# A change to a kernel

A Trainium2 kernel in Tile. Each change is traced through the code before it is run; then its result is given, and at the end why.

## The inputs

From the reference program:

~~~python
D_MODEL = 2048
BATCH = 1
SEQ = 256
DEPTH = 2
CTX_LEN = 256
GRID_W = 64
N_MOD = 6
NORM_EPS = 1e-6
NEG_INF = -1e30
ATTN_HEAD_DIM = 128
ATTN_Q_HEADS = (D_MODEL // 2) // ATTN_HEAD_DIM
ATTN_KV_HEADS = max(1, ATTN_Q_HEADS // 4)
ATTN_GROUP = ATTN_Q_HEADS // ATTN_KV_HEADS
WINDOW = 128
ATTN_BLOCK = 128
ROPE_THETA = 10000.0
GDN_HEAD_DIM = 128
GDN_HEADS = (D_MODEL // 2) // GDN_HEAD_DIM
GDN_CONV = 5
DELTA_CHUNK = 64
N_DIR = 2
FOURIER_GROUPS = 8
FOURIER_GROUP_DIM = D_MODEL // FOURIER_GROUPS
FFN_HIDDEN = -(-(8 * D_MODEL) // (3 * 256)) * 256
ATTN_W = ATTN_Q_HEADS * ATTN_HEAD_DIM
KV_W = ATTN_KV_HEADS * ATTN_HEAD_DIM
GDN_W = GDN_HEADS * GDN_HEAD_DIM
IN_SPLITS = (ATTN_W, KV_W, KV_W, 3 * GDN_W, GDN_W, N_DIR * GDN_HEADS, N_DIR * GDN_HEADS)
IN_WIDTH = sum(IN_SPLITS)
IN_OFFSETS = tuple(int(o) for o in np.cumsum(IN_SPLITS)[:-1])
MIX_WIDTH = ATTN_W + GDN_W
kernel_name = 'hybrid_swa_gdn_fourier_dit_trunk'
~~~

## The kernel

This version passes the check below. Parts that the changes do not touch are left out, as marked.

~~~python
import math
from contextlib import ExitStack
import numpy as np
import concourse.bass as bass
import concourse.tile as tile
from concourse import mybir
from concourse._compat import with_exitstack
F32 = mybir.dt.float32
F32R = mybir.dt.float32r
BF16 = mybir.dt.bfloat16
AF = mybir.ActivationFunctionType
ALU = mybir.AluOpType
AX = mybir.AxisListType
P = 128
D = 2048
KC = D // P
SEQ = 256
HID = 5632
NJ = HID // 512
JA = 6
EPS = 1e-6
HD = 128
NEG = -1.0e30
SQ = HD ** -0.5
AHEAD = 1
YS = 0.65
# ... lines 27 to 30 left out
YSUB = 1.5
MAN = []
MSHARE = 1.0
MRATE = 0.75
WHO = "ddppdd" + "dgdgpd" * 4 + "dg"
PRE = 4
SK_EV = 2
SK_M = 2
SK_P = 3
def ada_split():
    return [(m, k) for k in range(KC) for m in range(2)], WHO
@with_exitstack
def trunk(ctx: ExitStack, tc: tile.TileContext, a: dict, dbg=None, stop=None):
# ... lines 44 to 46 left out
    sb = ctx.enter_context(tc.tile_pool(name="sb", bufs=1))
    ps = ctx.enter_context(tc.tile_pool(name="ps", bufs=1, space=bass.MemoryType.PSUM))
    dr = ctx.enter_context(tc.tile_pool(name="dr", bufs=2, space=bass.MemoryType.DRAM))
    uid = [0]
    def T(shape, tag, bufs, dt=F32):
        uid[0] += 1
        return sb.tile(list(shape), dt, tag=tag, bufs=bufs, name=f"{tag}_{uid[0]}")
    def C(shape, name, dt=F32):
        return sb.tile(list(shape), dt, tag=name, bufs=1, name=name)
    def big(shape, dt=F32):
        return T(shape, "S16", 4, dt)
    def t4(shape, dt=F32):
        return T(shape, "T4", 3, dt)
    def kch(shape, dt=F32):
        return T(shape, "KCH", 2, dt)
    def ktok(shape, dt=F32):
        return T(shape, "KTOK", 2, dt)
    def vtok(shape, dt=F32):
        return T(shape, "VTOK", 2, dt)
    def zt(shape, dt=F32):
        return T(shape, "ZT", 2, dt)
    def at(shape, dt=F32):
        return T(shape, "A", 1, dt)
    def qch(shape, dt=F32):
        return T(shape, "QCH", 2, dt)
    def e2(shape, dt=F32):
        return T(shape, "E2", 3, dt)
    def c2(shape, dt=F32):
        return T(shape, "C2", 3, dt)
    def acc():
        uid[0] += 1
        return ps.tile([P, 512], F32, tag="acc", bufs=4, name=f"acc_{uid[0]}")
    def sm():
        uid[0] += 1
        return ps.tile([P, 512], F32, tag="sm", bufs=4, name=f"sm_{uid[0]}")
    clock = [0.0]
    def mm(out, l, r, start, stop):
        clock[0] += max(64, int(np.prod(r.shape[1:]))) * (4 if r.dtype == F32 else 1) / 2400.0
        nc.tensor.matmul(out, l, r, start=start, stop=stop)
    def col(n):
        return T([P, 8], "col", 12)[:, 0:n]
    V = nc.vector
    S = nc.scalar
    def split(hi, lo, src):
        S.activation(hi, src, AF.Copy)
        V.tensor_sub(lo, src, hi.bitcast(F32))
# ... lines 93 to 95 left out
    seq = []
    def load_w(src, n=1024):
        if not seq and not ahead:
            return load_w1(src, n)
        while seq and len(ahead) < 1 + AHEAD:
            ahead.append(load_w1(seq.pop(0)))
        return ahead.pop(0)
    def load_w1(src, n=1024):
        raw = T([P, 1024], "raw", 3)
        nc.sync.dma_start(raw[:, :n], src)
# ... lines 106 to 119 left out
    ident = C([P, P], "ident")
# ... lines 121 to 128 left out
    nc.gpsimd.memset(ones, 1.0)
    epsc = C([P, 1], "epsc")
    nc.gpsimd.memset(epsc, EPS)
    tri = C([P, 2, P], "tri")
    nc.gpsimd.dma_start(tri, a["k_tri"])
    maskd = []
    for d in range(2):
# ... lines 136 to 142 left out
    rowhl = C([36, 512], "rowhl", F32R)
    V.tensor_scalar_mul(rowhl, sel32.rearrange("p q f -> p (q f)"), 0.0)
    mc = C([P, 2, 6, KC], "mc")
    mk = C([P, KC, 2, 2], "mk")
    bada = C([P, 2, 6, KC], "bada")
    nc.gpsimd.dma_start(bada, a["b_ada"])
    gains = C([P, 4, 2, KC], "gains")
    nc.gpsimd.dma_start(gains, a["gains"])
    wconv = C([P, 24, 5], "wconv")
    nc.gpsimd.dma_start(wconv, a["w_conv"])
    off16 = C([P, 2, 32], "off16")
    nc.gpsimd.dma_start(off16, a["k_off16"])
    dy = dr.tile([2, 2, 8, 4, 32, 32], F32, tag="dy", name="dy", bufs=1)
    zero = T([P, 512], "C2", 3)
# ... lines 157 to 162 left out
    nc.gpsimd.dma_start(gnorm, a["gnorm"])
    def bcast_cols(dst, cols):
        n = len(cols)
        for q in range(0, n, 4):
            p = sm()
            m = min(4, n - q)
            for i in range(m):
                mm(p[:, i * P:(i + 1) * P], cols[q + i].to_broadcast([P, P]), ident, True, True)
            S.activation(dst(q, m), p[:, 0:m * P], AF.Copy)
    S.activation(c2c, c2c, AF.Silu)
    cb = C([P, 2, 1024], "cb")
    ccb = [ktok([P, 1024]) for _ in range(2)]
    bcast_cols(lambda q, m: cb.rearrange("p h f -> p (h f)")[:, q * P:(q + m) * P],
               [c2c[:, k, 0:1] for k in range(KC)])
    bcast_cols(lambda q, m: ccb[q // 8][:, (q % 8) * P:(q % 8 + m) * P],
               [c2c[:, k, 1:2] for k in range(KC)])
    def ada_dot(w, rows, dst, junk):
        V.scalar_tensor_tensor(out=junk, in0=w, scalar=1.0, in1=rows, op0=ALU.mult,
                               op1=ALU.mult, accum_out=dst)
# ... lines 182 to 196 left out
    order, who = ada_split()
    ada_it = ada_units()
    ada_n = [0]
    def bg(n):
        for _ in range(n):
            if ada_n[0] < 320:
                next(ada_it)
                ada_n[0] += 1
    def ada_until(mods):
        bg(max(0, 32 * mods - ada_n[0]))
    def rstd(ssq, n, dim):
        r = col(n)
        v = col(n)
        V.tensor_scalar(v, ssq, 1.0 / dim, EPS, ALU.mult, ALU.add)
        S.activation(r, v, AF.Sqrt)
        V.reciprocal(r, r)
        q = col(n)
        V.tensor_tensor(out=q, in0=r, in1=r, op=ALU.mult)
        V.tensor_tensor(out=q, in0=q, in1=v, op=ALU.mult)
        V.tensor_scalar(q, q, -0.5, 1.5, ALU.mult, ALU.add)
        V.tensor_tensor(out=r, in0=r, in1=q, op=ALU.mult)
        return r
    aacc = T([P, KC, 2, 2, 2], "K1", 3)
    nc.gpsimd.memset(aacc, 0.0)
    nraw = [0]
    def sraw():
        tag = ("araw", "OG", "ZT")[nraw[0] % 3]
        nraw[0] += 1
        return T([P, 1024], tag, 2)
    n_of, cnt = [], {}
    for w_ in who:
        n_of.append(cnt.setdefault(w_ == "p", 0))
        cnt[w_ == "p"] += 1
    def ada_strip(i):
# ... lines 231 to 237 left out
                    mm(p[:, 0:2], raw[:, kk * P:(kk + 1) * P], c2c[:, h * 8 + kk, :],
                       h == 0 and kk == 0, h == 1 and kk == 7)
            return lambda: V.tensor_copy(aacc[:, k, m, :, 0], p[:, 0:2])
        pacc = T([P, 4], "pacc", 8) if who[i] == "g" else None
        for h in range(2):
            raw = sraw()
            nc.sync.dma_start(raw, a["ada_d"][n_of[i], h])
# ... lines 245 to 264 left out
        src = (xt, ct)[i // 2][:, i % 2]
        nc.sync.dma_start(src, (a["x"], a["ctx"])[i // 2][i % 2])
        S.activation(kch([P, D], BF16), src, AF.Square, accum_out=ssq[:, i:i + 1])
    r0 = rstd(ssq, 4, D)
    dg = [T([P, 2, P], "K1", 3) for _ in range(2)]
    for i in range(4):
        V.tensor_scalar_mul(dg[i // 2][:, i % 2], ident, r0[:, i:i + 1])
    xnT = [f([P, 2, 512]) for f in (t4, t4, t4, at, kch, kch, vtok, vtok)]
    for k in range(KC):
        p = sm()
        for i, src in enumerate((ct, xt)):
            for t in range(2):
                mm(p[:, i * 256 + t * 128: i * 256 + t * 128 + 128], src[:, t, k * P:(k + 1) * P],
                   dg[1 - i][:, t], True, True)
        S.activation(xnT[k // 2][:, k % 2], p, AF.Copy)
    hT = [[big([P, KC, SEQ], F32R) for _ in range(2)] for _ in range(2)]
    sc1 = C([P, KC, 2], "sc1")
    def mod_h(scale, shift, src, hi, lo, eng=V):
        S.activation(hi, src, AF.Identity, scale=scale, bias=shift)
        tmp = T([P, 256], "K1", 3)
        eng.tensor_scalar(tmp, src, scale, shift, ALU.mult, ALU.add)
        eng.tensor_sub(lo, tmp, hi.bitcast(F32))
    def mm3(out, w, wsl, s, k, first, last, off):
        wh, wl = w
        o = out[:, off:off + 256]
        mm(o, wh[:, wsl], hT[s][0][:, k, :], first, False)
        mm(o, wl[:, wsl], hT[s][0][:, k, :], False, False)
        mm(o, wh[:, wsl], hT[s][1][:, k, :], False, last)
    def mm3w(out, w, wsl, k, first, last):
        mm3(out, w, wsl, 1, k, first, False, 0)
        mm3(out, w, wsl, 0, k, False, last, 256)
    p0 = [acc() for _ in range(4)]
    p0q = sm()
    pab = sm()
    def mod_k(k):
        V.tensor_tensor(out=mk[:, k], in0=aacc[:, k, :, :, 0], in1=aacc[:, k, :, :, 1], op=ALU.add)
        V.tensor_tensor(out=mk[:, k], in0=mk[:, k], in1=bada[:, 0, 0:2, k:k + 1].to_broadcast([P, 2, 2]), op=ALU.add)
        V.tensor_scalar(sc1[:, k], mk[:, k, 1], 1.0, gains[:, 0, 0, k:k + 1], ALU.add, ALU.mult)
        for s in range(2):
            mod_h(sc1[:, k, s:s + 1], mk[:, k, 0, s:s + 1], xnT[k // 2][:, k % 2, (1 - s) * 256:(2 - s) * 256],
                  hT[s][0][:, k], hT[s][1][:, k], nc.gpsimd)
    wk = {}
    def proj_k(k):
        w = wk.pop(k)
        for b in range(4):
            mm3w(p0[b], w, slice(b * P, (b + 1) * P), k, k == 0, k == KC - 1)
        mm3(p0q, w, slice(4 * P, 5 * P), 0, k, k == 0, False, 0)
        mm3(p0q, w, slice(5 * P, 6 * P), 0, k, False, k == KC - 1, 256)
        mm3w(pab[0:32], w, slice(6 * P, 6 * P + 32), k, k == 0, k == KC - 1)
# ... lines 314 to 336 left out
        V.tensor_tensor(out=l, in0=x, in1=l, op=ALU.subtract)
        V.tensor_scalar(l, l, -1e-3, 1e-3, ALU.max, ALU.min)
        V.scalar_tensor_tensor(out=y, in0=l, scalar=1.0, in1=y, op0=ALU.add, op1=ALU.mult)
# ... lines 340 to 347 left out
    V.tensor_tensor(out=zz[:, 0], in0=pv[:, :, 0:16],
                    in1=smallr[:, 0:1, :].to_broadcast([P, 4, 16]), op=ALU.add)
# ... lines 350 to 352 left out
    V.tensor_tensor(out=za, in0=za, in1=zz, op=ALU.min)
    za = exp_fine(za, [P, 2, 4, 16])
    S.activation(za, za, AF.Ln, bias=1.0)
    V.scalar_tensor_tensor(out=zz, in0=zz, scalar=0.0, in1=za, op0=ALU.max, op1=ALU.add)
    ea = exp_fine(smallr[:, 1, :], [P, 16])
    gg = C([P, 4, 8, 2], "gg")
    V.scalar_tensor_tensor(out=gg.rearrange("p c h d -> p c (h d)"), in0=zz[:, 0], scalar=-1.0,
                           in1=ea.unsqueeze(1).to_broadcast([P, 4, 16]), op0=ALU.mult, op1=ALU.mult)
    gc = C([P, 4, 8, 2], "gc")
    gl = C([P, 4, 8, 2], "gl")
    lbmg = C([P, 4, 8, 2], "lbmg")
    egc = C([P, 4, 8, 2], "egc")
    egl = C([P, 4, 8, 2], "egl")
    pgc = sm()
    for d in range(2):
        gd = T([P, 32], "gd", 2)
        V.tensor_copy(gd.rearrange("p (c h) -> p c h", c=4), gg[:, :, :, d])
# ... lines 370 to 373 left out
    V.scalar_tensor_tensor(out=lbmg.rearrange("p c h d -> p c (h d)"), in0=zz[:, 1], scalar=-1.0,
                           in1=gc.rearrange("p c h d -> p c (h d)"), op0=ALU.mult, op1=ALU.subtract)
    S.activation(egc, gc, AF.Exp)
    S.activation(egl, gl, AF.Exp)
    def conv_silu(p, blk, dst, n):
        ca = c2([P, n, 256])
        pv = p[:, 0:n * 256].rearrange("p (s t) -> p s t", s=n)
        S.activation(ca, pv, AF.Copy, scale=wconv[:, blk, 2:3])
        for j in (0, 1, 3, 4):
            o = j - 2
            lo, hi = max(0, -o), min(256, 256 - o)
            V.scalar_tensor_tensor(out=ca[:, :, lo:hi], in0=pv[:, :, lo + o:hi + o],
                                   scalar=wconv[:, blk, j:j + 1], in1=ca[:, :, lo:hi],
                                   op0=ALU.mult, op1=ALU.add)
        S.activation(dst, ca.rearrange("p s t -> p (s t)"), AF.Silu)
    ogdn = [None, None]
    heads = {}
    def gdn_alloc(g):
        heads[g] = dict(K=kch([P, 2, 512]), Kt=ktok([P, 2, 4, HD]), Vt=vtok([P, 2, 4, HD]), Q=qch([P, 2, 256]),
                        lk=T([P, 2, 4], "lk", 2), lq=T([P, 2, 2], "lq", 2))
        return heads[g]
    def turn(dst, src, tok_mul=None):
        p = sm()
        for c in range(4):
            nc.tensor.transpose(p[:, c * P:(c + 1) * P], src[:, c * P:(c + 1) * P], ident)
        S.activation(dst.rearrange("p c d -> p (c d)"), p, AF.Copy)
    def fin_k(H, g, hh, p):
        conv_silu(p, 8 + 2 * g + hh, H["K"][:, hh], 2)
        yield 6
        turn(H["Kt"][:, hh], H["K"][:, hh])
        sq = e2([P, 4, HD])
        V.tensor_tensor(out=sq, in0=H["Kt"][:, hh], in1=H["Kt"][:, hh], op=ALU.mult)
        V.tensor_reduce(out=H["lk"][:, hh], in_=sq, op=ALU.add, axis=AX.X)
    def fin_v(H, g, hh, p):
        vc = e2([P, 512])
        conv_silu(p, 16 + 2 * g + hh, vc, 2)
        yield 6
        turn(H["Vt"][:, hh], vc)
    def fin_q(H, g, hh, p):
        conv_silu(p, 2 * g + hh, H["Q"][:, hh], 1)
        yield 5
        sq = T([P, 256], "K1", 3)
        V.tensor_tensor(out=sq, in0=H["Q"][:, hh], in1=H["Q"][:, hh], op=ALU.mult)
        yield 2
        pq = sm()
        for c in range(2):
            mm(pq[:, c:c + 1], sq[:, c * P:(c + 1) * P], ones[:, 0:1], True, True)
        V.tensor_copy(H["lq"][:, hh], pq[:, 0:2])
    todo = []
    done = set()
    def add(gen, name=None):
        todo.append([gen, clock[0], name])
    def step():
        for t in list(todo):
            if t[1] <= clock[0]:
                d = next(t[0], None)
                if d is None:
                    todo.remove(t)
                    done.add(t[2])
                else:
                    t[1] = clock[0] + d * YS
    def drain(name=None):
        while todo and (name is None or name not in done):
            clock[0] = max(clock[0], min(t[1] for t in todo))
            step()
    def gdn_proj(g):
        if g >= 2:
            drain(f"core{g - 2}")
        H = gdn_alloc(g)
        for fin, base, n in ((fin_k, 8, 2), (fin_v, 16, 2), (fin_q, 0, 1)):
            for hh in range(2):
                p = acc()
                for hf in range(2):
                    w = load_w(a["w_gdn"][base + 2 * g + hh, hf])
                    for kk in range(8):
                        k = hf * 8 + kk
                        sl = slice(kk * P, (kk + 1) * P)
                        if n == 2:
                            mm3w(p, w, sl, k, k == 0, k == KC - 1)
                        else:
                            mm3(p, w, sl, 0, k, k == 0, k == KC - 1, 0)
                        step()
                add(fin(H, g, hh, p), f"fin{g}")
        add(gdn_core(g), f"core{g}")
    def bl(i, n=32):
        return slice(n * i, n * i + n)
    def gdn_core(g):
        yield 12
        while g > 0 and f"core{g - 1}" not in done:
            yield 1
        H = heads[g]
        K, Kt, Vt, Q = H["K"], H["Kt"], H["Vt"], H["Q"]
        hs = slice(2 * g, 2 * g + 2)
        gs = T([P, 128], "gsc", 2)
        off = [0]
        def sc_(*shape):
            n = int(np.prod(shape))
            v = gs[:, off[0]:off[0] + n]
            off[0] += n
            if len(shape) == 2:
                return v.rearrange("p (c h) -> p c h", c=shape[0])
            return v.rearrange("p (c h d) -> p c h d", c=shape[0], h=shape[1])
        lk, rk = sc_(4, 2), sc_(4, 2)
        lq, rq, nk, so2 = sc_(2, 2), sc_(2, 2), sc_(2, 2), sc_(2, 2)
        R, B, dvs, ner = sc_(4, 2, 2), sc_(4, 2, 2), sc_(4, 2, 2), sc_(4, 2, 2)
        so1 = sc_(2, 2, 2)
        S.activation(lk, H["lk"].rearrange("p h c -> p c h"), AF.Ln, bias=epsc)
        S.activation(lq, H["lq"].rearrange("p h c -> p c h"), AF.Ln, bias=epsc)
        S.activation(rk, lk, AF.Exp, scale=-0.5)
        S.activation(nk, lk[:, 2:4], AF.Exp, scale=0.5)
        S.activation(rq, lq, AF.Exp, scale=-0.5)
# ... lines 485 to 491 left out
        V.tensor_tensor(out=so2, in0=nk, in1=rq, op=ALU.mult)
# ... lines 493 to 496 left out
        V.tensor_tensor(out=dvs, in0=B, in1=gl[:, :, hs, :], op=ALU.add)
# ... lines 498 to 503 left out
        Z = [zt([P, 4, 2, P]) for _ in range(2)]
        Zv = [Z[d].rearrange("p c h f -> p (c h) f") for d in range(2)]
        A = at([P, 2, 2, 2, P])
        for hh in range(2):
# ... lines 508 to 515 left out
            for d in range(2):
# ... lines 517 to 521 left out
                E = e2([P, 4, P])
# ... lines 523 to 525 left out
                V.tensor_tensor(out=A[:, d, hh], in0=E[:, 2:4], in1=pk[:, 0:256].rearrange("p (c f) -> p c f", c=2),
                                op=ALU.mult)
                yield 2.4
        Zc = c2([P, 2, 8, 32])
        Zd1 = T([P, 8, 32], "K1", 3)
        for b in range(4):
            V.tensor_copy(Zc[bl(b), 0], Zv[0][bl(b), :, bl(b)])
            V.tensor_copy(Zd1[bl(b)], Zv[1][bl(b), :, bl(b)])
        V.transpose(Zc[:, 1].rearrange("p e f -> p (e f)"), Zd1.rearrange("p e f -> p (e f)"))
        dz = dr.tile([2, 8, 4, 32, 32], F32, tag="dz", name=f"dz{g}")
        S.dma_start(dz.rearrange("d e b r c -> (b r) (d e) c"), Zc.rearrange("p d e c -> p (d e) c"))
        YZ = t4([P, 3, 16, 16])
        Y2, Zi = YZ[:, 0:2], YZ[:, 2]
        Yf = Y2[:, 0].rearrange("p r c -> p (r c)")
        nc.gpsimd.memset(Yf, 0.0)
        nc.gpsimd.memset(Yf[:, 0:256:17], 1.0)
        Zm = t4([P, 2, 8, 32])
        V.tensor_tensor(out=Zm[:, 0], in0=Zc[:, 0], in1=off16[:, 0:1, :].to_broadcast([P, 8, 32]), op=ALU.mult)
        V.tensor_tensor(out=Zm[:, 1], in0=Zd1, in1=off16[:, 1:2, :].to_broadcast([P, 8, 32]), op=ALU.mult)
        yield LD1
        for s in range(2):
            sl = slice(16 * s, 16 * s + 16)
            S.dma_start(Zi[bl(s, 64)], dz[:, :, :, sl, sl].rearrange("d e b r c -> (d e b) r c"))
        yield LD2
        Y = Y2[:, 0]
        for k in range(15, 0, -1):
            tmp = T([P, 64], "t16", 2)
            tv = tmp[:, 0:k * (16 - k)].rearrange("p (r c) -> p r c", r=k)
            V.tensor_tensor(out=tv, in0=Zi[:, 0:k, k:k + 1].to_broadcast([P, k, 16 - k]),
                            in1=Y[:, k:k + 1, k:16].to_broadcast([P, k, 16 - k]), op=ALU.mult)
            V.tensor_tensor(out=Y[:, 0:k, k:16], in0=Y[:, 0:k, k:16], in1=tv, op=ALU.subtract)
# ... lines 557 to 561 left out
            for s in range(2):
                sl = slice(16 * s, 16 * s + 16)
                (S, nc.sync)[s].dma_start(dy[i][:, :, :, sl, sl].rearrange("d e b r c -> (d e b) r c"), Y2[bl(s, 64), i])
        yield LD3
        YD = t4([P, 2, 2, 8, 32])
        S.dma_start(YD.rearrange("p i d e c -> p (i d e) c"), dy.rearrange("i d e b r c -> (b r) (i d e) c"))
        yield LD4
        pQ = sm()
        pQv = pQ.rearrange("p (d e f) -> p d e f", d=2, e=8)
        for d in range(2):
            for e in range(8):
                for b in range(4):
                    mm(pQv[bl(b), d, e], Zm[bl(b), d, e], YD[bl(b), 1 - d, d, e], True, True)
        Q5 = e2([P, 2, 8, 32])
        V.tensor_copy(Q5, pQv)
        yield 2
        for i in (1, 0):
            pP = sm()
            pPv = pP.rearrange("p (d e f) -> p d e f", d=2, e=8)
            for d in range(2):
                for e in range(8):
                    for b in range(4):
                        x_, y_ = (Q5[bl(b), d, e], YD[bl(b), d, d, e])
                        if i != d:
                            x_, y_ = y_, x_
                        mm(pPv[bl(b), d, e], x_, y_, True, True)
            (pP0, pP1) = (pPv, pP1) if i == 0 else (None, pPv)
# ... lines 589 to 595 left out
        pQv = pQ[:, 0:256].rearrange("p (e f) -> p e f", e=8)
# ... lines 597 to 627 left out
        pQv = pQ.rearrange("p (e f) -> p e f", e=8)
# ... lines 629 to 706 left out
    def proj(warr, npair, lhs, ntile):
        out = [acc() for _ in range(ntile)]
        for kp in range(npair):
            wh, wl = load_w(warr[kp])
            for kk in range(2):
                k = 2 * kp + kk
                sl = slice(kk * 512, (kk + 1) * 512)
                for t in range(ntile):
                    h, l = lhs(k, t)
                    mm(out[t], h, wh[:, sl], k == 0, False)
                    mm(out[t], h, wl[:, sl], False, False)
                    mm(out[t], l, wh[:, sl], False, k == 2 * npair - 1)
                    step()
        return out
    def lhs_x(k, t):
        return tuple(hT[0][i][:, k, t * P:(t + 1) * P] for i in range(2))
    def lhs_kv(k, t):
        s, u = (1, t) if t < 2 else (0, t - 2)
        return tuple(hT[s][i][:, k, u * P:(u + 1) * P] for i in range(2))
    rope = C([P, 2, 3, 64], "rope")
    nc.gpsimd.dma_start(rope, a["k_rope"])
    def do_rope(dst, src, nh, t):
        sv = src.rearrange("p (h f) -> p h f", f=64)
        dv_ = dst.rearrange("p (h f) -> p h f", f=64)
        tmp = e2([P, nh * 2, 64])
        V.tensor_tensor(out=dv_, in0=sv, in1=rope[:, t, 0:1, :].to_broadcast([P, nh * 2, 64]), op=ALU.mult)
        V.tensor_tensor(out=tmp[:, 0::2], in0=sv[:, 1::2], in1=rope[:, t, 1:2, :].to_broadcast([P, nh, 64]), op=ALU.mult)
        V.tensor_tensor(out=tmp[:, 1::2], in0=sv[:, 0::2], in1=rope[:, t, 2:3, :].to_broadcast([P, nh, 64]), op=ALU.mult)
        V.tensor_tensor(out=dv_, in0=dv_, in1=tmp, op=ALU.add)
    dq = dr.tile([2, P, 4, 256], F32, tag="dq", name="dq", bufs=1)
    dk = dr.tile([P, 2, 4, P], F32, tag="dk", name="dk", bufs=1)
    dvv = dr.tile([P, 4, 256], F32, tag="dv", name="dvv", bufs=1)
    dzs = dr.tile([2, 2, P, 512], F32, tag="dzs", name="dzs", bufs=1)
    def fin_kv(pkv):
        for c in range(4):
            kr = c2([P, 512])
            if c < 2:
                S.activation(kr[:, 0:256], pkv[c][:, 0:256], AF.Copy)
            else:
                do_rope(kr[:, 0:256], pkv[c][:, 0:256], 2, c - 2)
            S.activation(kr[:, 256:512], pkv[c][:, 256:512], AF.Copy)
            nc.gpsimd.dma_start(dvv[:, c], kr[:, 256:512])
            yield 2
            p = sm()
            for h in range(2):
                nc.tensor.transpose(p[:, h * P:(h + 1) * P], kr[:, h * P:(h + 1) * P], ident)
            ks = T([P, 2, P], "K1", 3)
            V.tensor_copy(ks.rearrange("p h f -> p (h f)"), p[:, 0:256])
            nc.gpsimd.dma_start(dk[:, :, c], ks)
    def fin_qr(kv, pq_):
        for t in range(2):
            qr = c2([P, 512])
            do_rope(qr, pq_[t], 4, t)
            yield 4
            p = sm()
            for h in range(4):
                nc.tensor.transpose(p[:, h * P:(h + 1) * P], qr[:, h * P:(h + 1) * P], ident)
            qs = c2([P, 4, P])
            S.activation(qs.rearrange("p h f -> p (h f)"), p, AF.Copy)
            nc.gpsimd.dma_start(dq[kv][:, :, t * P:(t + 1) * P], qs)
    def fin_z(hf, pz):
        for t in range(2):
            zs = c2([P, 512])
            S.activation(zs, pz[t], AF.Silu)
            nc.gpsimd.dma_start(dzs[hf, t], zs)
        yield 1
    att = {}
    def attend(kv):
        for hp in range(2):
            if kv == 0:
                if hp == 0:
                    q4 = ktok([P, 4, 256])
                    nc.gpsimd.dma_start(q4, dq[0])
                qT = q4[:, hp * 2:hp * 2 + 2]
            else:
                qT = qch([P, 2, 256])
                nc.gpsimd.dma_start(qT, dq[kv][:, hp * 2:hp * 2 + 2])
            yield 3
            for i in range(2):
                h = kv * 4 + hp * 2 + i
                for t in range(2):
                    pscore = sm()
                    mm(pscore, qT[:, i, t * P:(t + 1) * P], att["kT"][:, kv, :], True, False)
                    c = 3 - t
                    mm(pscore[:, c * P:(c + 1) * P], identb, maskd[1 - t], False, True)
                    st = col(4)
                    V.tensor_reduce(out=st[:, 0:1], in_=pscore, op=ALU.max, axis=AX.X)
                    V.tensor_scalar(st[:, 0:1], st[:, 0:1], SQ, smallr[:, 2, h:h + 1], ALU.mult, ALU.max)
                    V.tensor_scalar_mul(st[:, 1:2], st[:, 0:1], -1.0)
                    pr = c2([P, 512])
                    S.activation(pr, pscore, AF.Exp, scale=SQ, bias=st[:, 1:2], accum_out=st[:, 2:3])
                    S.activation(st[:, 3:4], smallr[:, 2, h:h + 1], AF.Exp, bias=st[:, 1:2])
                    V.tensor_tensor(out=st[:, 2:3], in0=st[:, 2:3], in1=st[:, 3:4], op=ALU.add)
                    V.reciprocal(st[:, 2:3], st[:, 2:3])
                    S.activation(pr, pr, AF.Copy, scale=st[:, 2:3])
                    yield 3.5
                    p = sm()
                    for c in range(4):
                        nc.tensor.transpose(p[:, c * P:(c + 1) * P], pr[:, c * P:(c + 1) * P], ident)
                    PT = e2([P, 4, P])
                    S.activation(PT.rearrange("p c f -> p (c f)"), p, AF.Copy)
                    yield 1
                    po = sm()
                    for c in range(4):
                        mm(po[:, 0:P], att["V"][:, c, kv * P:(kv + 1) * P], PT[:, c, :], c == 0, c == 3)
                    ts_ = slice(t * P, (t + 1) * P)
                    split(mrg[0][:, h, ts_], mrg[1][:, h, ts_], po[:, 0:P])
    H = gdn_alloc(0)
    for hh in range(2):
        add(fin_k(H, 0, hh, p0[hh]))
    for hh in range(2):
        add(fin_v(H, 0, hh, p0[2 + hh]))
    for hh in range(2):
        add(fin_q(H, 0, hh, p0q[:, hh * 256:(hh + 1) * 256]))
    add(gdn_core(0), "core0")
    rate[0] = MRATE
    pool_share[0] = MSHARE
    for i, g in ((0, 1), (1, 2), (2, 3)):
        seq.extend(a["w_att"][i, j] for j in range(8))
        seq.extend(a["w_gdn"][b + 2 * g + hh, hf] for b in (8, 16, 0) for hh in range(2) for hf in range(2))
    seq.extend(a["w_att"][i, j] for i in (3, 4) for j in range(8))
    if MAN:
        man = tc.manual_schedule(engines={getattr(mybir.EngineType, e) for e in MAN})
        man.__enter__()
    add(fin_kv(proj(a["w_att"][0], 8, lhs_kv, 4)))
    gdn_proj(1)
    add(fin_qr(0, proj(a["w_att"][1], 8, lhs_x, 2)))
    gdn_proj(2)
    add(fin_qr(1, proj(a["w_att"][2], 8, lhs_x, 2)))
    gdn_proj(3)
    mrg = [big([P, KC, SEQ], F32R) for _ in range(2)]
    def attend_later(kv):
        while "core2" not in done:
            yield 1
        if not att:
            att["kT"] = kch([P, 2, 512])
            nc.gpsimd.dma_start(att["kT"], dk.rearrange("p h c f -> p h (c f)"))
            att["V"] = vtok([P, 4, 256])
            nc.gpsimd.dma_start(att["V"], dvv)
        yield from attend(kv)
    for kv in range(2):
# ... lines 848 to 851 left out
    if MAN:
        man.__exit__(None, None, None)
    for hf in range(2):
        zs = ktok([P, 2, 4, HD])
        sz = col(8)
        for t in range(2):
            nc.gpsimd.dma_start(zs[:, t].rearrange("p h f -> p (h f)"), dzs[hf, t])
# ... lines 859 to 882 left out
    def make_row(gate, gain):
        gcol = T([P, KC], "gcol", 1)
        V.tensor_tensor(out=gcol, in0=gate, in1=gain, op=ALU.mult)
        rows = [T([P, 1024], "OG", 2) for _ in range(2)]
        bcast_cols(lambda q, m: rows[q // 8][:, (q % 8) * P:(q % 8 + m) * P], [gcol[:, k:k + 1] for k in range(KC)])
        return rows
    def evac_y(pt, y, ssy, n, add, rows):
        for t in range(2):
            dst = y[:, t, n * 512:(n + 1) * 512]
            if ssy is None:
                S.activation(dst, pt[t], AF.Copy)
                continue
            src = pt[t]
            if add:
                V.tensor_tensor(out=dst, in0=pt[t], in1=dst, op=ALU.add)
                src = dst
            S.activation(T([P, 512], "K1", 3, BF16), src, AF.Square, accum_out=ssy[:, t, n:n + 1])
            V.tensor_tensor(out=dst, in0=src, in1=rows[n // 2][:, (n % 2) * 512:(n % 2) * 512 + 512], op=ALU.mult)
    def post_norm(x, y, ssy, sq=None, emit=None):
        for t in range(2):
            s1 = col(1)
# ... lines 904 to 913 left out
    def pre_norm(x, s4, l, m, gain):
        sc = T([P, KC], "psc", 1)
        V.scalar_tensor_tensor(out=sc, in0=mc[:, l, m + 1], scalar=1.0, in1=gain, op0=ALU.add, op1=ALU.mult)
        hi, lo = big([P, KC, SEQ], F32R), big([P, KC, SEQ], F32R)
        dg = T([P, 2, P], "K1", 3)
        for t in range(2):
            s1 = col(1)
            V.tensor_reduce(out=s1, in_=s4[:, t], op=ALU.add, axis=AX.X)
            r = rstd(s1, 1, D)
            V.tensor_scalar_mul(dg[:, t], ident, r)
        for k2 in range(KC // 2):
            p = sm()
            for i in range(2):
                for t in range(2):
                    k = k2 * 2 + i
                    mm(p[:, i * 256 + t * P:i * 256 + t * P + P], x[:, t, k * P:(k + 1) * P], dg[:, t], True, True)
            for i in range(2):
                k = k2 * 2 + i
                mod_h(sc[:, k:k + 1], mc[:, l, m, k:k + 1], p[:, i * 256:(i + 1) * 256], hi[:, k], lo[:, k])
        return hi, lo
    def ffn(l, x, s4, y, rows_of):
        hi, lo = pre_norm(x, s4, l, 3, gains[:, 2, l])
        hsl = lambda k, t: (hi[:, k, t * P:(t + 1) * P], lo[:, k, t * P:(t + 1) * P])
        ssy = T([P, 2, 4], "ssy", 2)
        tags = [t4, t4, t4, at, kch, kch, ktok, ktok, vtok, vtok, zt, zt]
        def fin_hid(sg, pu, hh, hl):
            hv = [c2([P, 512]) for t in range(2)]
            for t in range(2):
                V.tensor_tensor(out=hv[t], in0=sg[t], in1=pu[t], op=ALU.mult)
            yield 3
            for t in range(2):
                p = sm()
                for i in range(4):
                    nc.tensor.transpose(p[:, i * P:(i + 1) * P], hv[t][:, i * P:(i + 1) * P], ident)
                pv = p.rearrange("p (i f) -> p i f", i=4)
                S.activation(hh[:, :, t * P:(t + 1) * P], pv, AF.Copy)
                V.tensor_sub(hl[:, :, t * P:(t + 1) * P], pv, hh[:, :, t * P:(t + 1) * P].bitcast(F32))
# ... lines 951 to 964 left out
            def lhs_h(k, t):
                return tuple(hid[k // 4][i][:, k % 4, t * P:(t + 1) * P] for i in range(2))
# ... lines 967 to 989 left out
    def rows_0():
        ada_until(4)
        return make_row(mc[:, 0, 5], gains[:, 3, 0])
# ... lines 993 to 1017 left out
    DD = [t.rearrange("p (k n) -> p k n", k=2) for t in dft[0:2]]
    CL = [t.rearrange("p (k n) -> p k n", k=2) for t in dft[2:4]]
    SL = [t.rearrange("p (k n) -> p k n", k=2) for t in dft[4:6]]
    NS = [t.rearrange("p (k n) -> p k n", k=2) for t in ndl]
    three = ((0, 0), (0, 1), (1, 0))
    yt = []
    hh_ = (hi, lo)
    for g2 in range(4):
        yh = (t4, t4, kch, kch)[g2]([P, 4, SEQ], F32R)
        yl = (t4, at, vtok, vtok)[g2]([P, 4, SEQ], F32R)
        yt.append((yh, yl))
        for gi in range(2):
            g = g2 * 2 + gi
            ab_h, ab_l = ktok([P, 2, 258], F32R), zt([P, 2, 258], F32R)
            for t in range(2):
                p = sm()
                i = 0
# ... lines 1035 to 1063 left out
    def rows_1():
        ada_until(10)
        return make_row(mc[:, 1, 5], gains[:, 3, 1])
# ... lines 1067 to 1069 left out
def consts():
# ... lines 1071 to 1077 left out
    for q in range(4):
        sel[q, q] = sel[32 + q, q] = 1
    k["k_sel"] = sel
    off = np.zeros((4, 2, 16, 2, 2, 16), f)
    off[:, 0, :, 0, 1] = 1
    off[:, 1, :, 1, 0] = 1
    k["k_off16"] = off.reshape(P, 2, 32)
    inv = 10000.0 ** (-np.arange(32, dtype=np.float64) / 32)
    rows = np.repeat(np.arange(SEQ // 64), 64)
    cols = np.tile(np.arange(64), SEQ // 64)
# ... lines 1088 to 1094 left out
    C_, S_ = np.cos(ph), np.sin(ph)
# ... lines 1096 to 1117 left out
    order, who = ada_split()
# ... lines 1119 to 1144 left out
    def nk(wm, nn):
        kk = wm.shape[0] // 256
        return c(wm.reshape(kk, 2, P, nn, 512).transpose(3, 0, 2, 1, 4).reshape(nn, kk, P, 1024))
# ... lines 1148 to 1154 left out
_INS = ['x', 'c', 'ctx', 'c_ctx', 'w_ada', 'b_ada', 'g_pre_mix', 'g_post_mix', 'g_pre_ffn', 'g_post_ffn',
        'w_in', 'w_conv', 'attn_sink', 'gdn_a_log', 'gdn_dt_bias', 'gdn_norm', 'w_out_mix', 'w_fourier',
        'w_gate', 'w_up', 'w_down']
def kernel(**inputs):
# ... lines 1159 to 1163 left out
    for n, v in arrays.items():
        a[n] = nc.dram_tensor(f"in_{n}", v.shape, mybir.dt.from_np(v.dtype), kind="ExternalInput").ap()
    a["out"] = nc.dram_tensor("out", (2, P, D), F32, kind="ExternalOutput").ap()
# ... lines 1167 to 1171 left out
~~~

## The check

Each version is built for the chip and then run in the instruction-level simulator with its race detector on. The run must end, and the outputs must be finite and agree with the reference within bounds. A version can fail by a data race, a semaphore race, a deadlock, NaN or inf, wrong values, a read of memory that it has not written, or a refusal by the build. The simulator fills memory that was never written with NaN and refuses most reads of bytes that still belong to an earlier tile. Tile gives a tile its slot at its first write; tiles of one tag take their slots in the order in which the code first writes them, while other ready work may be reordered; a deadlock over slots is found when the kernel is built.

## Change 1, to the kernel above

~~~diff
--- before.py
+++ after.py
@@ -56,17 +56,17 @@
     def big(shape, dt=F32):
         return T(shape, "S16", 4, dt)
     def t4(shape, dt=F32):
-        return T(shape, "T4", 3, dt)
+        return T(shape, "T4", 2, dt)
     def kch(shape, dt=F32):
         return T(shape, "KCH", 2, dt)
     def ktok(shape, dt=F32):
-        return T(shape, "KTOK", 2, dt)
+        return T(shape, "KTOK", 1, dt)
     def vtok(shape, dt=F32):
-        return T(shape, "VTOK", 2, dt)
+        return T(shape, "VTOK", 1, dt)
     def zt(shape, dt=F32):
-        return T(shape, "ZT", 2, dt)
+        return T(shape, "ZT", 4, dt)
     def at(shape, dt=F32):
-        return T(shape, "A", 1, dt)
+        return T(shape, "A", 2, dt)
     def qch(shape, dt=F32):
         return T(shape, "QCH", 2, dt)
     def e2(shape, dt=F32):
@@ -84,7 +84,7 @@
         clock[0] += max(64, int(np.prod(r.shape[1:]))) * (4 if r.dtype == F32 else 1) / 2400.0
         nc.tensor.matmul(out, l, r, start=start, stop=stop)
     def col(n):
-        return T([P, 8], "col", 12)[:, 0:n]
+        return T([P, 8], "col", 10)[:, 0:n]
     V = nc.vector
     S = nc.scalar
     def split(hi, lo, src):
@@ -129,7 +129,7 @@
     nc.gpsimd.memset(ones, 1.0)
     epsc = C([P, 1], "epsc")
     nc.gpsimd.memset(epsc, EPS)
-    tri = C([P, 2, P], "tri")
+    tri = T([P, 2, P], "K1", 3)
     nc.gpsimd.dma_start(tri, a["k_tri"])
     maskd = []
     for d in range(2):
@@ -143,14 +143,13 @@
     rowhl = C([36, 512], "rowhl", F32R)
     V.tensor_scalar_mul(rowhl, sel32.rearrange("p q f -> p (q f)"), 0.0)
     mc = C([P, 2, 6, KC], "mc")
-    mk = C([P, KC, 2, 2], "mk")
     bada = C([P, 2, 6, KC], "bada")
     nc.gpsimd.dma_start(bada, a["b_ada"])
     gains = C([P, 4, 2, KC], "gains")
     nc.gpsimd.dma_start(gains, a["gains"])
     wconv = C([P, 24, 5], "wconv")
     nc.gpsimd.dma_start(wconv, a["w_conv"])
-    off16 = C([P, 2, 32], "off16")
+    off16 = C([P, 32], "off16")
     nc.gpsimd.dma_start(off16, a["k_off16"])
     dy = dr.tile([2, 2, 8, 4, 32, 32], F32, tag="dy", name="dy", bufs=1)
     zero = T([P, 512], "C2", 3)
@@ -171,7 +170,7 @@
             S.activation(dst(q, m), p[:, 0:m * P], AF.Copy)
     S.activation(c2c, c2c, AF.Silu)
     cb = C([P, 2, 1024], "cb")
-    ccb = [ktok([P, 1024]) for _ in range(2)]
+    ccb = [ktok([P, 1024]), vtok([P, 1024])]
     bcast_cols(lambda q, m: cb.rearrange("p h f -> p (h f)")[:, q * P:(q + m) * P],
                [c2c[:, k, 0:1] for k in range(KC)])
     bcast_cols(lambda q, m: ccb[q // 8][:, (q % 8) * P:(q % 8 + m) * P],
@@ -216,13 +215,16 @@
         V.tensor_scalar(q, q, -0.5, 1.5, ALU.mult, ALU.add)
         V.tensor_tensor(out=r, in0=r, in1=q, op=ALU.mult)
         return r
-    aacc = T([P, KC, 2, 2, 2], "K1", 3)
-    nc.gpsimd.memset(aacc, 0.0)
+    adat = T([P, 256], "K1", 3)
+    nc.gpsimd.memset(adat[:, 0:128], 0.0)
+    aacc = adat[:, 0:128].rearrange("p (k m s h) -> p k m s h", k=KC, m=2, s=2)
+    mk = adat[:, 128:192].rearrange("p (k m s) -> p k m s", k=KC, m=2)
+    sc1 = adat[:, 192:224].rearrange("p (k s) -> p k s", k=KC)
     nraw = [0]
     def sraw():
-        tag = ("araw", "OG", "ZT")[nraw[0] % 3]
+        tag, n = (("araw", 2), ("OG", 2), ("ZT", 4))[nraw[0] % 3]
         nraw[0] += 1
-        return T([P, 1024], tag, 2)
+        return T([P, 1024], tag, n)
     n_of, cnt = [], {}
     for w_ in who:
         n_of.append(cnt.setdefault(w_ == "p", 0))
@@ -238,7 +240,7 @@
                     mm(p[:, 0:2], raw[:, kk * P:(kk + 1) * P], c2c[:, h * 8 + kk, :],
                        h == 0 and kk == 0, h == 1 and kk == 7)
             return lambda: V.tensor_copy(aacc[:, k, m, :, 0], p[:, 0:2])
-        pacc = T([P, 4], "pacc", 8) if who[i] == "g" else None
+        pacc = T([P, 4], "pacc", 4) if who[i] == "g" else None
         for h in range(2):
             raw = sraw()
             nc.sync.dma_start(raw, a["ada_d"][n_of[i], h])
@@ -266,19 +268,18 @@
         nc.sync.dma_start(src, (a["x"], a["ctx"])[i // 2][i % 2])
         S.activation(kch([P, D], BF16), src, AF.Square, accum_out=ssq[:, i:i + 1])
     r0 = rstd(ssq, 4, D)
-    dg = [T([P, 2, P], "K1", 3) for _ in range(2)]
+    dg = c2([P, 2, 2, P])
     for i in range(4):
-        V.tensor_scalar_mul(dg[i // 2][:, i % 2], ident, r0[:, i:i + 1])
-    xnT = [f([P, 2, 512]) for f in (t4, t4, t4, at, kch, kch, vtok, vtok)]
+        V.tensor_scalar_mul(dg[:, i // 2, i % 2], ident, r0[:, i:i + 1])
+    xnT = [f([P, 2, 512]) for f in (t4, t4, at, at, kch, kch, zt, zt)]
     for k in range(KC):
         p = sm()
         for i, src in enumerate((ct, xt)):
             for t in range(2):
                 mm(p[:, i * 256 + t * 128: i * 256 + t * 128 + 128], src[:, t, k * P:(k + 1) * P],
-                   dg[1 - i][:, t], True, True)
+                   dg[:, 1 - i, t], True, True)
         S.activation(xnT[k // 2][:, k % 2], p, AF.Copy)
     hT = [[big([P, KC, SEQ], F32R) for _ in range(2)] for _ in range(2)]
-    sc1 = C([P, KC, 2], "sc1")
     def mod_h(scale, shift, src, hi, lo, eng=V):
         S.activation(hi, src, AF.Identity, scale=scale, bias=shift)
         tmp = T([P, 256], "K1", 3)
@@ -363,6 +364,8 @@
     lbmg = C([P, 4, 8, 2], "lbmg")
     egc = C([P, 4, 8, 2], "egc")
     egl = C([P, 4, 8, 2], "egl")
+    tri = T([P, 2, P], "K1", 3)
+    nc.gpsimd.dma_start(tri, a["k_tri"])
     pgc = sm()
     for d in range(2):
         gd = T([P, 32], "gd", 2)
@@ -388,37 +391,49 @@
         S.activation(dst, ca.rearrange("p s t -> p (s t)"), AF.Silu)
     ogdn = [None, None]
     heads = {}
-    def gdn_alloc(g):
-        heads[g] = dict(K=kch([P, 2, 512]), Kt=ktok([P, 2, 4, HD]), Vt=vtok([P, 2, 4, HD]), Q=qch([P, 2, 256]),
-                        lk=T([P, 2, 4], "lk", 2), lq=T([P, 2, 2], "lq", 2))
-        return heads[g]
-    def turn(dst, src, tok_mul=None):
+    lens = C([P, 4, 2, 6], "lens")
+    fins_left = {g: 6 for g in range(4)}
+    dK = dr.tile([4, P, 2, 512], F32, tag="dK", name="dK", bufs=1)
+    dKt = dr.tile([4, P, 2, 512], F32, tag="dKt", name="dKt", bufs=1)
+    dVt = dr.tile([4, P, 2, 512], F32, tag="dVt", name="dVt", bufs=1)
+    dQ = dr.tile([4, P, 2, 256], F32, tag="dQ", name="dQ", bufs=1)
+    def turn(src):
         p = sm()
+        dst = e2([P, 512])
         for c in range(4):
             nc.tensor.transpose(p[:, c * P:(c + 1) * P], src[:, c * P:(c + 1) * P], ident)
-        S.activation(dst.rearrange("p c d -> p (c d)"), p, AF.Copy)
-    def fin_k(H, g, hh, p):
-        conv_silu(p, 8 + 2 * g + hh, H["K"][:, hh], 2)
+        S.activation(dst, p, AF.Copy)
+        return dst
+    def fin_k(g, hh, p):
+        kc = e2([P, 512])
+        conv_silu(p, 8 + 2 * g + hh, kc, 2)
+        S.dma_start(dK[g][:, hh], kc)
         yield 6
-        turn(H["Kt"][:, hh], H["K"][:, hh])
-        sq = e2([P, 4, HD])
-        V.tensor_tensor(out=sq, in0=H["Kt"][:, hh], in1=H["Kt"][:, hh], op=ALU.mult)
-        V.tensor_reduce(out=H["lk"][:, hh], in_=sq, op=ALU.add, axis=AX.X)
-    def fin_v(H, g, hh, p):
+        kt = turn(kc)
+        S.dma_start(dKt[g][:, hh], kt)
+        sq = c2([P, 4, HD])
+        kv_ = kt.rearrange("p (c f) -> p c f", c=4)
+        V.tensor_tensor(out=sq, in0=kv_, in1=kv_, op=ALU.mult)
+        V.tensor_reduce(out=lens[:, g, hh, 0:4], in_=sq, op=ALU.add, axis=AX.X)
+        fins_left[g] -= 1
+    def fin_v(g, hh, p):
         vc = e2([P, 512])
         conv_silu(p, 16 + 2 * g + hh, vc, 2)
         yield 6
-        turn(H["Vt"][:, hh], vc)
-    def fin_q(H, g, hh, p):
-        conv_silu(p, 2 * g + hh, H["Q"][:, hh], 1)
-        yield 5
+        S.dma_start(dVt[g][:, hh], turn(vc))
+        fins_left[g] -= 1
+    def fin_q(g, hh, p):
+        qc = c2([P, 256])
+        conv_silu(p, 2 * g + hh, qc, 1)
+        S.dma_start(dQ[g][:, hh], qc)
         sq = T([P, 256], "K1", 3)
-        V.tensor_tensor(out=sq, in0=H["Q"][:, hh], in1=H["Q"][:, hh], op=ALU.mult)
-        yield 2
+        V.tensor_tensor(out=sq, in0=qc, in1=qc, op=ALU.mult)
+        yield 6
         pq = sm()
         for c in range(2):
             mm(pq[:, c:c + 1], sq[:, c * P:(c + 1) * P], ones[:, 0:1], True, True)
-        V.tensor_copy(H["lq"][:, hh], pq[:, 0:2])
+        V.tensor_copy(lens[:, g, hh, 4:6], pq[:, 0:2])
+        fins_left[g] -= 1
     todo = []
     done = set()
     def add(gen, name=None):
@@ -437,9 +452,6 @@
             clock[0] = max(clock[0], min(t[1] for t in todo))
             step()
     def gdn_proj(g):
-        if g >= 2:
-            drain(f"core{g - 2}")
-        H = gdn_alloc(g)
         for fin, base, n in ((fin_k, 8, 2), (fin_v, 16, 2), (fin_q, 0, 1)):
             for hh in range(2):
                 p = acc()
@@ -453,16 +465,17 @@
                         else:
                             mm3(p, w, sl, 0, k, k == 0, k == KC - 1, 0)
                         step()
-                add(fin(H, g, hh, p), f"fin{g}")
-        add(gdn_core(g), f"core{g}")
+                add(fin(g, hh, p))
+        add(gdn_a(g), f"a{g}")
+        add(gdn_b(g), f"b{g}")
     def bl(i, n=32):
         return slice(n * i, n * i + n)
-    def gdn_core(g):
-        yield 12
-        while g > 0 and f"core{g - 1}" not in done:
+    def gdn_a(g):
+        while fins_left[g] or (g > 0 and f"a{g - 1}" not in done) or (g > 1 and f"b{g - 2}" not in done):
             yield 1
-        H = heads[g]
-        K, Kt, Vt, Q = H["K"], H["Kt"], H["Vt"], H["Q"]
+        K, Q = kch([P, 2, 512]), qch([P, 2, 256])
+        S.dma_start(K, dK[g])
+        S.dma_start(Q, dQ[g])
         hs = slice(2 * g, 2 * g + 2)
         gs = T([P, 128], "gsc", 2)
         off = [0]
@@ -477,8 +490,8 @@
         lq, rq, nk, so2 = sc_(2, 2), sc_(2, 2), sc_(2, 2), sc_(2, 2)
         R, B, dvs, ner = sc_(4, 2, 2), sc_(4, 2, 2), sc_(4, 2, 2), sc_(4, 2, 2)
         so1 = sc_(2, 2, 2)
-        S.activation(lk, H["lk"].rearrange("p h c -> p c h"), AF.Ln, bias=epsc)
-        S.activation(lq, H["lq"].rearrange("p h c -> p c h"), AF.Ln, bias=epsc)
+        S.activation(lk, lens[:, g, :, 0:4].rearrange("p h c -> p c h"), AF.Ln, bias=epsc)
+        S.activation(lq, lens[:, g, :, 4:6].rearrange("p h c -> p c h"), AF.Ln, bias=epsc)
         S.activation(rk, lk, AF.Exp, scale=-0.5)
         S.activation(nk, lk[:, 2:4], AF.Exp, scale=0.5)
         S.activation(rq, lq, AF.Exp, scale=-0.5)
@@ -526,7 +539,7 @@
                 V.tensor_tensor(out=A[:, d, hh], in0=E[:, 2:4], in1=pk[:, 0:256].rearrange("p (c f) -> p c f", c=2),
                                 op=ALU.mult)
                 yield 2.4
-        Zc = c2([P, 2, 8, 32])
+        Zc = T([P, 2, 8, 32], "Zc", 1)
         Zd1 = T([P, 8, 32], "K1", 3)
         for b in range(4):
             V.tensor_copy(Zc[bl(b), 0], Zv[0][bl(b), :, bl(b)])
@@ -534,23 +547,22 @@
         V.transpose(Zc[:, 1].rearrange("p e f -> p (e f)"), Zd1.rearrange("p e f -> p (e f)"))
         dz = dr.tile([2, 8, 4, 32, 32], F32, tag="dz", name=f"dz{g}")
         S.dma_start(dz.rearrange("d e b r c -> (b r) (d e) c"), Zc.rearrange("p d e c -> p (d e) c"))
-        YZ = t4([P, 3, 16, 16])
+        YZ = t4([P, 4, 16, 16])
         Y2, Zi = YZ[:, 0:2], YZ[:, 2]
         Yf = Y2[:, 0].rearrange("p r c -> p (r c)")
         nc.gpsimd.memset(Yf, 0.0)
         nc.gpsimd.memset(Yf[:, 0:256:17], 1.0)
-        Zm = t4([P, 2, 8, 32])
-        V.tensor_tensor(out=Zm[:, 0], in0=Zc[:, 0], in1=off16[:, 0:1, :].to_broadcast([P, 8, 32]), op=ALU.mult)
-        V.tensor_tensor(out=Zm[:, 1], in0=Zd1, in1=off16[:, 1:2, :].to_broadcast([P, 8, 32]), op=ALU.mult)
         yield LD1
         for s in range(2):
             sl = slice(16 * s, 16 * s + 16)
             S.dma_start(Zi[bl(s, 64)], dz[:, :, :, sl, sl].rearrange("d e b r c -> (d e b) r c"))
+        V.tensor_tensor(out=Zc.rearrange("p d e c -> p (d e) c"), in0=Zc.rearrange("p d e c -> p (d e) c"),
+                        in1=off16.unsqueeze(1).to_broadcast([P, 16, 32]), op=ALU.mult)
         yield LD2
         Y = Y2[:, 0]
         for k in range(15, 0, -1):
-            tmp = T([P, 64], "t16", 2)
-            tv = tmp[:, 0:k * (16 - k)].rearrange("p (r c) -> p r c", r=k)
+            tmp = YZ[:, 3].rearrange("p r c -> p (r c)")[:, (k % 4) * 64:(k % 4) * 64 + k * (16 - k)]
+            tv = tmp.rearrange("p (r c) -> p r c", r=k)
             V.tensor_tensor(out=tv, in0=Zi[:, 0:k, k:k + 1].to_broadcast([P, k, 16 - k]),
                             in1=Y[:, k:k + 1, k:16].to_broadcast([P, k, 16 - k]), op=ALU.mult)
             V.tensor_tensor(out=Y[:, 0:k, k:16], in0=Y[:, 0:k, k:16], in1=tv, op=ALU.subtract)
@@ -562,16 +574,26 @@
             for s in range(2):
                 sl = slice(16 * s, 16 * s + 16)
                 (S, nc.sync)[s].dma_start(dy[i][:, :, :, sl, sl].rearrange("d e b r c -> (d e b) r c"), Y2[bl(s, 64), i])
+        heads[g] = dict(K=K, Q=Q, Z=Z, Zv=Zv, A=A, Zc=Zc, sc=(ner, dvs, so1, so2))
+    def gdn_b(g):
+        while f"a{g}" not in done or (g > 0 and f"b{g - 1}" not in done):
+            yield 1
+        H = heads[g]
+        K, Q, Z, Zv, A, Zc = (H[n] for n in ("K", "Q", "Z", "Zv", "A", "Zc"))
+        ner, dvs, so1, so2 = H["sc"]
         yield LD3
         YD = t4([P, 2, 2, 8, 32])
         S.dma_start(YD.rearrange("p i d e c -> p (i d e) c"), dy.rearrange("i d e b r c -> (b r) (i d e) c"))
+        Kt, Vt = ktok([P, 2, 4, HD]), vtok([P, 2, 4, HD])
+        S.dma_start(Kt.rearrange("p h c d -> p h (c d)"), dKt[g])
+        S.dma_start(Vt.rearrange("p h c d -> p h (c d)"), dVt[g])
         yield LD4
         pQ = sm()
         pQv = pQ.rearrange("p (d e f) -> p d e f", d=2, e=8)
         for d in range(2):
             for e in range(8):
                 for b in range(4):
-                    mm(pQv[bl(b), d, e], Zm[bl(b), d, e], YD[bl(b), 1 - d, d, e], True, True)
+                    mm(pQv[bl(b), d, e], Zc[bl(b), d, e], YD[bl(b), 1, d, e], True, True)
         Q5 = e2([P, 2, 8, 32])
         V.tensor_copy(Q5, pQv)
         yield 2
@@ -581,8 +603,8 @@
             for d in range(2):
                 for e in range(8):
                     for b in range(4):
-                        x_, y_ = (Q5[bl(b), d, e], YD[bl(b), d, d, e])
-                        if i != d:
+                        x_, y_ = Q5[bl(b), d, e], YD[bl(b), 0, d, e]
+                        if i == 1:
                             x_, y_ = y_, x_
                         mm(pPv[bl(b), d, e], x_, y_, True, True)
             (pP0, pP1) = (pPv, pP1) if i == 0 else (None, pPv)
@@ -775,7 +797,7 @@
         for hp in range(2):
             if kv == 0:
                 if hp == 0:
-                    q4 = ktok([P, 4, 256])
+                    q4 = at([P, 4, 256])
                     nc.gpsimd.dma_start(q4, dq[0])
                 qT = q4[:, hp * 2:hp * 2 + 2]
             else:
@@ -811,37 +833,36 @@
                         mm(po[:, 0:P], att["V"][:, c, kv * P:(kv + 1) * P], PT[:, c, :], c == 0, c == 3)
                     ts_ = slice(t * P, (t + 1) * P)
                     split(mrg[0][:, h, ts_], mrg[1][:, h, ts_], po[:, 0:P])
-    H = gdn_alloc(0)
+    def in_turn(*gens):
+        for gen in gens:
+            yield from gen
+            yield 1
     for hh in range(2):
-        add(fin_k(H, 0, hh, p0[hh]))
-    for hh in range(2):
-        add(fin_v(H, 0, hh, p0[2 + hh]))
-    for hh in range(2):
-        add(fin_q(H, 0, hh, p0q[:, hh * 256:(hh + 1) * 256]))
-    add(gdn_core(0), "core0")
+        add(in_turn(fin_k(0, hh, p0[hh]), fin_q(0, hh, p0q[:, hh * 256:(hh + 1) * 256]), fin_v(0, hh, p0[2 + hh])))
+    add(gdn_a(0), "a0")
+    add(gdn_b(0), "b0")
     rate[0] = MRATE
     pool_share[0] = MSHARE
-    for i, g in ((0, 1), (1, 2), (2, 3)):
-        seq.extend(a["w_att"][i, j] for j in range(8))
+    seq.extend(a["w_att"][0, j] for j in range(8))
+    for g in range(1, 4):
         seq.extend(a["w_gdn"][b + 2 * g + hh, hf] for b in (8, 16, 0) for hh in range(2) for hf in range(2))
-    seq.extend(a["w_att"][i, j] for i in (3, 4) for j in range(8))
+    seq.extend(a["w_att"][i, j] for i in range(1, 5) for j in range(8))
     if MAN:
         man = tc.manual_schedule(engines={getattr(mybir.EngineType, e) for e in MAN})
         man.__enter__()
     add(fin_kv(proj(a["w_att"][0], 8, lhs_kv, 4)))
-    gdn_proj(1)
-    add(fin_qr(0, proj(a["w_att"][1], 8, lhs_x, 2)))
-    gdn_proj(2)
-    add(fin_qr(1, proj(a["w_att"][2], 8, lhs_x, 2)))
-    gdn_proj(3)
+    for g in range(1, 4):
+        gdn_proj(g)
+    for kv in range(2):
+        add(fin_qr(kv, proj(a["w_att"][1 + kv], 8, lhs_x, 2)))
     mrg = [big([P, KC, SEQ], F32R) for _ in range(2)]
     def attend_later(kv):
-        while "core2" not in done:
+        while "b2" not in done:
             yield 1
         if not att:
-            att["kT"] = kch([P, 2, 512])
+            att["kT"] = zt([P, 2, 512])
             nc.gpsimd.dma_start(att["kT"], dk.rearrange("p h c f -> p h (c f)"))
-            att["V"] = vtok([P, 4, 256])
+            att["V"] = zt([P, 4, 256])
             nc.gpsimd.dma_start(att["V"], dvv)
         yield from attend(kv)
     for kv in range(2):
@@ -852,7 +873,7 @@
     if MAN:
         man.__exit__(None, None, None)
     for hf in range(2):
-        zs = ktok([P, 2, 4, HD])
+        zs = zt([P, 2, 4, HD])
         sz = col(8)
         for t in range(2):
             nc.gpsimd.dma_start(zs[:, t].rearrange("p h f -> p (h f)"), dzs[hf, t])
@@ -935,7 +956,7 @@
         hi, lo = pre_norm(x, s4, l, 3, gains[:, 2, l])
         hsl = lambda k, t: (hi[:, k, t * P:(t + 1) * P], lo[:, k, t * P:(t + 1) * P])
         ssy = T([P, 2, 4], "ssy", 2)
-        tags = [t4, t4, t4, at, kch, kch, ktok, ktok, vtok, vtok, zt, zt]
+        tags = [t4, t4, at, at, kch, kch, ktok, vtok, zt, zt, zt, zt]
         def fin_hid(sg, pu, hh, hl):
             hv = [c2([P, 512]) for t in range(2)]
             for t in range(2):
@@ -1024,11 +1045,11 @@
     hh_ = (hi, lo)
     for g2 in range(4):
         yh = (t4, t4, kch, kch)[g2]([P, 4, SEQ], F32R)
-        yl = (t4, at, vtok, vtok)[g2]([P, 4, SEQ], F32R)
+        yl = (at, at, ktok, vtok)[g2]([P, 4, SEQ], F32R)
         yt.append((yh, yl))
         for gi in range(2):
             g = g2 * 2 + gi
-            ab_h, ab_l = ktok([P, 2, 258], F32R), zt([P, 2, 258], F32R)
+            ab_h, ab_l = zt([P, 2, 258], F32R), zt([P, 2, 258], F32R)
             for t in range(2):
                 p = sm()
                 i = 0
@@ -1078,10 +1099,9 @@
     for q in range(4):
         sel[q, q] = sel[32 + q, q] = 1
     k["k_sel"] = sel
-    off = np.zeros((4, 2, 16, 2, 2, 16), f)
-    off[:, 0, :, 0, 1] = 1
-    off[:, 1, :, 1, 0] = 1
-    k["k_off16"] = off.reshape(P, 2, 32)
+    off = np.zeros((4, 2, 16, 2, 16), f)
+    off[:, 0, :, 1] = 1
+    k["k_off16"] = off.reshape(P, 32)
     inv = 10000.0 ** (-np.arange(32, dtype=np.float64) / 32)
     rows = np.repeat(np.arange(SEQ // 64), 64)
     cols = np.tile(np.arange(64), SEQ // 64)
~~~

### Trace

1. The hunks in order.
- Bufs: T4 3→2, KTOK 2→1, VTOK 2→1, ZT 2→4, A 1→2, `col` 12→10.
- `tri` becomes a K1 tile and is loaded again before `pgc`. `off16` becomes `[P,32]`. `ccb` takes one KTOK and one VTOK.
- `aacc`, `mk` and `sc1` become views of one K1 tile, `adat`. `sraw` passes bufs per tag. `pacc` 8→4.
- `dg` moves to C2. `xnT` uses two each of T4, A, KCH and ZT.
- `lens`, `dK`, `dKt`, `dVt` and `dQ` are new. The fins spill to DRAM.
- `gdn_core` splits into `gdn_a` and `gdn_b`. `Zc` has its own tag with bufs 1. `Zm` and `t16` go.
- The products for `pQ` and `pP` are rewritten.
- `in_turn` is new, the projection order changes, and `kT`, `V`, `q4`, `zs` and the FFN and Fourier lists change tags. The host mask changes too.

2. Space, in bytes per partition. The 4 KiB tags give −4 −4 −4 +8 +4 = 0 KiB. Removed: tri 1024, off16 128, t16 512, mk 256, sc1 128, col 64, pacc 64, lk and lq 96, together 2272. Added: Zc 2048 and lens 192, together 2240. The net is −32, and rounding small tiles up does not turn it into growth. Space closes.

3. `adat` ranges: aacc 16·2·2·2 = 128 columns at 0, mk 64 at 128, sc1 32 at 192, ending at 224 of 256. `memset(adat[:, 0:128])` covers the accumulated part. `mod_k` writes mk and then sc1 before reading each. K1 has three slots; adat holds one and the `tmp` of `mod_h` rotates through two. `tri` is written twice, each time by its own DMA. If an unseen core line reads the second `tri`, that tile stays live and still leaves two slots.

4. `xnT` needs 2 T4, 2 A, 2 KCH and 2 ZT. ZT has four slots, so strips that use ZT through `sraw` keep two. `ccb` holds KTOK and VTOK, neither of which `xnT` takes now. `dg` is 512 floats, one C2 tile. Are the indices the same? `dg[1 - i][:, t]` becomes `dg[:, 1 - i, t]`, the same values.

5. Mask and products. `off[:, 0, :, 1] = 1` marks rows of the first half and columns of the second. `Zc[:,1]` is the block transpose of `Zd1`, so the old lower mask on `Zd1` is this upper mask on `Zc[:,1]`. Call the masked block M, and take YD[0] = Y and YD[1] = Yᵀ (the line that makes index 1 is left out; the old d=0 formula already uses it so). New Q = MᵀYᵀ. For i=0, QᵀY = YMY. For i=1, YᵀQ = (YMY)ᵀ. Old d=1 had Q = MY, then Y·MY and (MY)ᵀYᵀ, the same two matrices. The values agree. The in-place mask follows the `dz` store in the code, and Tile orders that write after the DMA's read.

6. `tmp` in `YZ[:, 3]`: k=15 uses offset 192 and 15 columns; k=8 uses offset 0 and 64; k=1 uses offset 64 and 15. The largest is 64 columns inside a 64-column window. Reuse four trips later is a tracked overlap on VectorE.

7. Slots across `gdn_a(g+1)` and `gdn_b(g)`. `gdn_a(g+1)` waits for `b{g-1}`, so at most two heads' sets are live: KCH 2, QCH 2, A 2, gsc 2, ZT 4, T4 (YZ and YD) 2. All match the bufs. KTOK and VTOK are taken only in `gdn_b`, which runs serially through `f"b{g - 1}" not in done`.

8. `Zc` has one slot. Can `Zc(g+1)` be traced before `pQ(g)` reads `Zc(g)`? Possibly, if LD3+LD4 exceeds four yields of 2.4. The copy into `Zc(g+1)` then waits for the release. `pQ(g)` needs `Zc(g)`, YD and an sm bank, and none of these comes from `Zc(g+1)`. `Zd1` holds one K1 slot meanwhile, and YZ takes the other T4 slot. No cycle is found.

9. `dy` is one DRAM tile. Can `a(g+1)` overwrite it before `b(g)` reads it? Both become free once `b{g-1}` and `a{g}` are done, `a(g+1)` only if `fins_left[g+1]` is also 0. `b(g)` reads after LD3; `a(g+1)` writes after 4·2.4 + LD1 + LD2. The LD values are left out; the overwrite would need LD3 above 9.6+LD1+LD2, which is unlikely for one latency constant of a family. Tile tracks the conflict on `dy` either way, so only trace order matters.

10. The spilled fins. `dK[g][:, hh]` is `[P,512]` and takes kc. `lens[:, g, hh, 0:4]` takes a reduction of `[P,4,HD]`; 4:6 takes pq. `gdn_a` starts only at `fins_left[g]` = 0, and each fin decrements after its last write is traced, so every spill is written before its load. In `turn`, kc is freed by transposes that need only sm, so three held E2 tiles do not block `dst`.

11. `in_turn` delays `fin_v`, so `p0[2]` and `p0[3]` stay in acc while `proj` asks for four. out[2] waits for them. The fins depend on sm, E2, C2 and K1, not on acc, and ready TensorE work may pass the blocked matmuls. It closes.

12. Names in `gdn_b`: K, Q, Z, Zv, A, Zc, ner, dvs, so1, so2, Kt and Vt are bound. `hs`, `R` and `rk` are not; whether lines 597 to 706 use them is not printed.

13. Attention. `kT` and `V` take 2 ZT beside Z(3)'s 2: four. `q4` shares A with A(3): two. Is `dq` written before it is read? `fin_qr(1)` is now added after its projection, behind `gdn_proj(3)`, and needs two yields of 4·0.65 before its last store. `attend_later` waits only for `b2`. If `attend_later(1)` is added at once and `b2` is already done, `dq[1]` is read before it is written. Lines 848 to 851 decide when it is added, and the yields that decide `b2` are also left out. At least about 92 µs of the counted clock separate the end of `gdn_proj(2)` from that point, so the case is open.

14. The later lists. The FFN has 2 T4, 2 A, 2 KCH, 1 KTOK, 1 VTOK and 4 ZT, twelve against the exact bufs. Fourier has `yh` T4, T4, KCH, KCH and `yl` A, A, KTOK, VTOK, with ab in ZT. If `dft` and `ndl` do not sit in these tags, it fits.

15. Weighing. No printed line fails with certainty. The riskiest new access is the load of `dq[1]` in `attend`, guarded only by `while "b2" not in done`; its failure would be a read of unwritten DRAM. Next come an unbound name in the hidden part of `gdn_b` and the single `dy`. Slot counts, algebra and spills close on printed lines, notably the `b{g-2}` guard of `gdn_a`. A pass is forecast, with little margin.

Verdict before the run: it passes the check (chance of passing: 56 in 100).

### Result

The version produced NaN or inf.

~~~text
NonfiniteError: dq_1712 has 65536 nan elements, 100%
~~~

## Trying a fix

Step 13 names it. The 65536 elements of dq_1712 match 128·2·256, one `dq[1]` load of `attend`; 100% NaN means neither `fin_qr(1)` store preceded it. `attend_later` must wait for its own `fin_qr`; the `dk` and `dvv` loads lack the same guard on `fin_kv`.

~~~diff
--- before.py
+++ after.py
@@ -851,12 +851,12 @@
         man = tc.manual_schedule(engines={getattr(mybir.EngineType, e) for e in MAN})
         man.__enter__()
-    add(fin_kv(proj(a["w_att"][0], 8, lhs_kv, 4)))
+    add(fin_kv(proj(a["w_att"][0], 8, lhs_kv, 4)), "kv")
     for g in range(1, 4):
         gdn_proj(g)
     for kv in range(2):
-        add(fin_qr(kv, proj(a["w_att"][1 + kv], 8, lhs_x, 2)))
+        add(fin_qr(kv, proj(a["w_att"][1 + kv], 8, lhs_x, 2)), f"qr{kv}")
     mrg = [big([P, KC, SEQ], F32R) for _ in range(2)]
     def attend_later(kv):
-        while "b2" not in done:
+        while "b2" not in done or "kv" not in done or f"qr{kv}" not in done:
             yield 1
         if not att:
~~~

Each name enters `done` only after its generator has traced its last store, so the loads of `dq`, `dk` and `dvv` then follow their writes and Tile orders them. The named generators wait on no attention, so no cycle arises, and no tile or byte is added. A later fault may still be hidden: the single `dy`, the left-out part of `gdn_b`, or slots in the late lists. The message's fault itself should close. Chance of passing: 77 in 100.

The patched version passed the check.

The run confirms that the added guards clear the NaN; it was not run on a chip. The patch cures the fault: `attend` now starts only after its own `fin_qr`. It gives up tracing attention before those stores. No run tested the `"kv"` condition alone, so its need is unproven. A `qs` store also has 65536 elements, so the count alone does not single out the load. The single `dy`, kept safe from `gdn_a` of the next head only by yields, could take a similar guard.

## Why change 1 failed

The deciding rule comes from the code and Tile: dependencies follow traced order, so a load traced before its store gets no wait on it. In the original kernel `fin_qr(1)` was added before `gdn_proj(3)`, whose steps let it finish. That distance, and no test of a name, protected the load; the change adds `fin_qr(1)` after `gdn_proj(3)` and takes the distance away.

A chip would be harmed: the load would fetch stale DRAM bytes. The Trainium skill, in "DMA: Bandwidth & Descriptors", gives a wait on the first DMA's completion semaphore as the ordering for a dependent one.

The trace in hindsight. Step 13 reached the exact access, then left it "open", and step 15 forecast a pass over it. The 92 µs of step 13 argued the other way: gdn_proj(3) is about 51 µs of counted clock and the two projections about 41, all of it time in which `b2` can finish, while `fin_qr(1)` starts only at the end.

It also asked about the last store, after two yields of 2.6 µs. The first load precedes even the first store if it runs within one such yield. The printed text defines `attend_later` right after the adds of `fin_qr`, with no `drain` printed between them; the lines that add it are left out.

Step 15 ranked hidden names in `gdn_b` and the single `dy` next; the patched version keeps both unchanged, so neither was a fault that this check shows.

To carry over. When a change moves a producer generator later in a clock-driven trace, check that each consumer of its DRAM tile is still traced after the producer's store: by a wait on that producer's completion name or on a counter such as `fins_left`, by a wait on a generator that itself waits for it, or by a `drain`. A wait on a generator that does not depend on the producer protects it only by distance.
